# A change to a kernel

A Trainium2 kernel in Tile. Each change is traced through the code before it is run; then its result is given, and at the end why.

## The inputs

From the reference program:

~~~python
D_MODEL = 2048
BATCH = 1
SEQ = 128
DEPTH = 2
DEC_BATCH = 1
DEC_SEQ = 128
PAST_LEN = 128
GRID_W = 64
HEAD_DIM = 64
SHORT_W = 3
ATT_WIDTH = 3 * D_MODEL // 8
N_ATT_HEADS = ATT_WIDTH // HEAD_DIM
N_KV_HEADS = N_ATT_HEADS // 3
ATT_GROUP = N_ATT_HEADS // N_KV_HEADS
ATT_KV = N_KV_HEADS * HEAD_DIM
WINDOW = 128
BLOCK = 128
ROPE_THETA = 10000.0
NEG_INF = -1e30
HY_CH = D_MODEL // 4
HY_ORDER = 2
HY_N_FILT = HY_ORDER - 1
HY_BANDS = 16
HY_EMB = 1 + 2 * HY_BANDS
HY_FFN = 64
HY_MOD_SHIFT = 0.05
HY_DECAY_MIN = -math.log(1e-2) / 1.5
HY_DECAY_MAX = -math.log(1e-2) / 0.3
RWKV_WIDTH = D_MODEL - ATT_WIDTH - HY_CH
N_RWKV_HEADS = RWKV_WIDTH // HEAD_DIM
DECAY_LORA = 96
AAA_LORA = 96
GATE_LORA = 256
RWKV_GN_EPS = 64e-5
MIX_WIDTH = ATT_WIDTH + HY_CH + RWKV_WIDTH
D_FF = 4 * D_MODEL
N_MOD = 6
RMS_EPS = 1e-6
IN_WIDTHS = (ATT_WIDTH, ATT_KV, ATT_KV, (HY_ORDER + 1) * HY_CH, 3 * RWKV_WIDTH,
             2 * DECAY_LORA, 2 * AAA_LORA, GATE_LORA)
~~~

The reference program's inputs, by name, type and shape:

~~~text
x_prompt: float32 [1, 128, 2048]
x_sample: float32 [1, 128, 2048]
cache_k: float32 [1, 2, 128, 4, 64]
cache_v: float32 [1, 2, 128, 4, 64]
state_rwkv: float32 [1, 2, 2, 12, 64, 64]
c: float32 [1, 2048]
c_ctx: float32 [2048]
ada_w: float32 [2, 2048, 12288]
ada_b: float32 [2, 12288]
norm_w: float32 [2, 4, 2048]
w_in: float32 [2, 2048, 5760]
w_out: float32 [2, 2048, 2048]
attn_sink: float32 [2, 12]
hy_short_w: float32 [2, 3, 1536]
hy_f1: float32 [2, 33, 64]
hy_b1: float32 [2, 64]
hy_f2: float32 [2, 64, 64]
hy_b2: float32 [2, 64]
hy_f3: float32 [2, 64, 1024]
hy_decay: float32 [2, 1024]
hy_skip: float32 [2, 1, 512]
rw_short_w: float32 [2, 3, 2304]
rw_w0: float32 [2, 2, 768]
rw_w_up: float32 [2, 2, 96, 768]
rw_a0: float32 [2, 2, 768]
rw_a_up: float32 [2, 2, 96, 768]
rw_g_up: float32 [2, 256, 768]
rw_k_k: float32 [2, 768]
rw_k_a: float32 [2, 768]
rw_r_k: float32 [2, 12, 64]
rw_gn_w: float32 [2, 768]
rw_gn_b: float32 [2, 768]
mlp_w1: float32 [2, 2048, 8192]
mlp_w2: float32 [2, 8192, 2048]
~~~

## The kernel

This version passes the check below. Parts that the changes do not touch are left out, as marked.

~~~python
# ... lines 1 to 6 stand in the diff
F32 = mybir.dt.float32
F32R = mybir.dt.float32r
BF16 = mybir.dt.bfloat16
U8 = mybir.dt.uint8
AF = mybir.ActivationFunctionType
ALU = mybir.AluOpType
AX = mybir.AxisListType
D = 2048
KT = 16
# ... lines 16 to 23 left out
TWO_PI = 2.0 * math.pi
MAGIC = 1.5 * 2.0 ** 23
C_Q, C_K, C_V, C_HY, C_R, C_WA, C_G = 0, 768, 1024, 1280, 2816, 5120, 5504
def _shape_constants():
    c = {}
    c["ident"] = np.eye(128)
# ... lines 30 to 35 left out
    for b in range(3):
        for h in range(2):
            o6[64 * h:64 * h + 64, 6 * b + 2 * b + h] = 1
            s6[2 * b + h, 128 * b + 64 * h:128 * b + 64 * h + 64] = 1
# ... lines 40 to 48 stand in the diff
    c["ropec"] = np.concatenate([np.cos(ar)] * 2 + [np.cos(ac)] * 2, 1)
    c["ropes"] = np.concatenate([-np.sin(ar), np.sin(ar), -np.sin(ac), np.sin(ac)], 1)
    th = 2 * math.pi * ((t[:, None] * t[None, :]) % 256) / 256.0
    alt = (-1.0) ** t
# ... lines 53 to 88 left out
CLASSES = ((128, "t0"), (512, "t1"), (1024, "k1"), (2112, "k2"), (4096, "k4"))
class Pools:
    def __init__(self, pool, caps=None):
        self.pool, self.n, self.caps = pool, 0, caps
    def __call__(self, shape, dt=F32, tag=None, bufs=None):
        self.n += 1
        name = f"{tag or self.pool.name}_{self.n}"
        if self.caps and not bufs:
            size = int(np.prod(shape[1:])) * {U8: 1, BF16: 2}.get(dt, 4)
            tag = next(c for n, c in CLASSES if size <= n)
            bufs = self.caps[tag]
# ... lines 100 to 122 stand in the diff
        self.dr = Pools(es.enter_context(tc.tile_pool(name="dr", bufs=1, space=bass.MemoryType.DRAM)))
        self.side = Side()
        self.adaq = deque()
# ... lines 126 to 129 left out
    def late(self, ins, back=8):
        if len(self.anchors) > back:
            self.tc.add_manual_dep(ins.ins, self.anchors[-1 - back],
                                   mybir.DependencyInfo(mybir.DependencyClass.Sync, mybir.DependencyReason.DATA), reason="late")
        return ins
    def wide(self, tag):
        t = [[self.sb([128, 1024], F32, tag=tag) for h in range(2)] for g in range(2)]
        return [[t[g][c // 2][:, (c % 2) * 512:(c % 2 + 1) * 512] for c in range(4)] for g in range(2)]
    def load(self, out, in_, back=8):
        return self.late(self.nc.gpsimd.dma_start(out, in_), back)
    def zero(self, ap, back=8):
        return self.late(self.nc.gpsimd.memset(ap, 0.0), back)
    def sm(self):
        return self.ps([128, 512], F32, tag="sm", bufs=self.o["sm_bufs"])
    def mm(self):
        return self.ps([128, 1024], F32, tag="mm", bufs=self.o["mm_bufs"])
    def cst(self, name):
        o, n = COFF[name]
        return self.const[:, o:o + n]
    def split(self, src, shape, tag, bufs=None):
        nc = self.nc
        hi = self.sb(shape, F32R, tag=tag + "h", bufs=bufs)
        lo = self.sb(shape, F32R, tag=tag + "l", bufs=bufs)
# ... lines 153 to 155 left out
    def wload(self, src, nk, ncol):
        nc = self.nc
        t = [self.sb([128, 1024], dt, tag=tag, bufs=self.o[key]) for dt, tag, key in
             ((F32, "wr", "raw"), (F32R, "wh", "hi"), (F32R, "wl", "lo"))]
        raw, hi, lo = (x[:, 0:nk * ncol] for x in t)
        v = lambda x: x.rearrange("p (k c) -> p k c", k=nk)
        nc.sync.dma_start(v(raw), src.rearrange("(k p) c -> p k c", p=128))
        nc.scalar.copy(hi, raw)
        nc.vector.tensor_sub(lo, raw, hi)
        return v(hi), v(lo)
    def setup(self):
        nc, sb, A = self.nc, self.sb, self.A
        self.const = sb([128, CONST.shape[1]], F32, tag="const", bufs=1)
        nc.scalar.dma_start(self.const[:], A["const"])
        self.masks = sb([128, MASKS.shape[1]], U8, tag="masks", bufs=1)
# ... lines 171 to 173 left out
        self.ident = self.cst("ident")
# ... lines 175 to 177 left out
        self.x = self.wide("x")
# ... lines 179 to 182 left out
        th = sb([32, 128], F32, tag="cth")
        nc.scalar.activation(th[:], crow[:], AF.Tanh, scale=0.5)
        nc.vector.scalar_tensor_tensor(th[:], th[:], 1.0, crow[:], op0=ALU.add, op1=ALU.mult)
# ... lines 186 to 195 stand in the diff
    def params(self, l):
        nc, sb, A = self.nc, self.sb, self.A
        P = type("P", (), {})()
        groups = [
            [("rwsw", A["rw_short_w"][l].rearrange("w (b p) -> (w b) p", p=128), 54),
             ("hysw", A["hy_short_w"][l].rearrange("w (b p) -> (w b) p", p=128), 36),
             ("w0", A["rw_w0"][l].rearrange("d (b p) -> (d b) p", p=128), 12),
             ("a0", A["rw_a0"][l].rearrange("d (b p) -> (d b) p", p=128), 12),
             ("kk", A["rw_k_k"][l].rearrange("(b p) -> b p", p=128), 6),
             ("ka", A["rw_k_a"][l].rearrange("(b p) -> b p", p=128), 6)],
            [("rk", A["rw_r_k"][l].rearrange("h k -> (h k)").rearrange("(b p) -> b p", p=128), 6),
             ("gw", A["rw_gn_w"][l].rearrange("(b p) -> b p", p=128), 6),
             ("gb", A["rw_gn_b"][l].rearrange("(b p) -> b p", p=128), 6),
             ("nw0", A["norm_w"][l, 0].rearrange("(b p) -> b p", p=128), 16),
             ("nw2", A["norm_w"][l, 2].rearrange("(b p) -> b p", p=128), 16)],
            [("ab", A["ada_b"][l].rearrange("(b p) -> b p", p=128), 96)],
        ]
        for i, gr in enumerate(groups):
            n = sum(r for _, _, r in gr)
            rows = sb([n, 128], F32, tag=f"prow{i}")
# ... lines 216 to 221 left out
            pv = sb([128, n], F32, tag=f"pv{i}", bufs=2)
            nc.scalar.copy(pv[:], ps[:, 0:n])
            o = 0
            for nm, ap, r in gr:
                setattr(P, nm, pv[:, o:o + r])
                o += r
        P.hw = sb([128, 24], F32, tag="phw", bufs=2)
        nc.vector.tensor_scalar_mul(P.hw[:, 0:12], P.w0, 0.5)
        nc.vector.tensor_scalar_mul(P.hw[:, 12:24], P.a0, 0.5)
        P.kc = sb([128, 12], F32, tag="pkc", bufs=2)
        nc.vector.tensor_scalar_mul(P.kc[:, 0:6], P.ka, 0.5)
        nc.vector.tensor_scalar(P.kc[:, 6:12], P.ka, -0.5, 1.0, op0=ALU.mult, op1=ALU.add)
        P.sink = sb([128, 2 * NH], F32, tag="psink", bufs=2)
        nc.gpsimd.dma_start(P.sink[:, 0:NH], A["attn_sink"][l].partition_broadcast(128))
        nc.vector.tensor_scalar_mul(P.sink[:, NH:], P.sink[:, 0:NH], -1.0)
        P.mod = {i: sb([128, KT, 2], F32, tag=f"mod{i}", bufs=2) for i in (0, 1, 3, 4)}
        P.gate = {i: self.dr([2, D], F32, tag=f"gate{l}_{i}") for i in (2, 5)}
# ... lines 239 to 281 stand in the diff
        for i in vecs:
            for cg in range(4):
                self.adaq.append(((l, i, cg), self.ada_group(l, P, i, cg)))
    def ada_step(self, n):
        while n > 0 and self.adaq:
            try:
                next(self.adaq[0][1])
# ... lines 289 to 294 stand in the diff
    def rstd(self, parts, n):
        nc, sb = self.nc, self.sb
        s = sb([128, 1], F32, tag="rs1")
# ... lines 298 to 303 left out
    def sumsq(self, src, dst):
        j = self.sb([128, 512], BF16, tag="junk")
        self.nc.scalar.activation(j[:], src, AF.Square, accum_out=dst)
# ... lines 307 to 309 left out
    def norm(self, P, parts, isc, ish):
        nc, sb = self.nc, self.sb
        act = [(sb([128, 4, 256], F32R, tag="acth"), sb([128, 4, 256], F32R, tag="actl")) for c in range(4)]
        rst = [self.rstd(parts[g][:], D) for g in range(2)]
        for c in range(4):
            for g in range(2):
# ... lines 316 to 318 left out
                pv = ps[:].rearrange("p (a b) -> p a b", a=4)
# ... lines 320 to 329 left out
                hi = act[c][0][:, :, g * 128:(g + 1) * 128]
# ... lines 331 to 333 left out
    def ws(self, act, w, widths, ps):
        nc = self.nc
        ncol = sum(widths)
        nk = 2 if ncol > 256 else 4
        for kq in range(KT // nk):
            hi, lo = self.wload(w[kq * nk * 128:(kq + 1) * nk * 128, :], nk, ncol)
            for kk in range(nk):
                k = kq * nk + kk
                hh, hl = act[k // 4][0][:, k % 4, :], act[k // 4][1][:, k % 4, :]
                c0 = 0
                for b, wd in enumerate(widths):
                    o = ps[0:wd, b * 256:(b + 1) * 256]
                    h, lw = hi[:, kk, c0:c0 + wd], lo[:, kk, c0:c0 + wd]
                    m = nc.tensor.matmul(o, lhsT=h, rhs=hh, start=(k == 0 and b % 2 == 0), stop=False, skip_group_check=True)
                    if b == 0 and kk == 0:
                        self.anchors.append(m.ins.name)
                    nc.tensor.matmul(o, lhsT=h, rhs=hl, start=False, stop=False, skip_group_check=True)
# ... lines 351 to 372 stand in the diff
        v = ps.rearrange("p (g t) -> p g t", g=2)
        u = self.sb([128, 2, 128], F32, tag=tag, bufs=bufs)
        nc.scalar.activation(u[:], v, AF.Copy, scale=wv[:, nb + b:nb + b + 1])
        nc.vector.scalar_tensor_tensor(u[:, :, 1:], v[:, :, :-1], wv[:, b:b + 1], u[:, :, 1:], op0=ALU.mult, op1=ALU.add)
        nc.vector.scalar_tensor_tensor(u[:, :, :-1], v[:, :, 1:], wv[:, 2 * nb + b:2 * nb + b + 1], u[:, :, :-1], op0=ALU.mult, op1=ALU.add)
        return u
    def sin_(self, ps, bias, tag):
        nc, sb = self.nc, self.sb
# ... lines 381 to 383 left out
        nc.vector.tensor_scalar(n[:], x[:], 1.0 / TWO_PI, MAGIC, op0=ALU.mult, op1=ALU.add)
        nc.vector.tensor_scalar_sub(n[:], n[:], MAGIC)
        p1 = float(np.float32(6.28125))
        p2 = float(np.float32(TWO_PI - p1))
        nc.vector.scalar_tensor_tensor(x[:], n[:], -p1, x[:], op0=ALU.mult, op1=ALU.add)
# ... lines 389 to 394 left out
    def hyena_filter(self, l):
        nc, sb, A = self.nc, self.sb, self.A
# ... lines 397 to 410 left out
        ps = self.sm()
# ... lines 412 to 414 left out
        ps = self.sm()
# ... lines 416 to 428 left out
        hs = sb([128, 512], F32, tag="hhs")
# ... lines 430 to 434 left out
        for i, (m, src) in enumerate((("cosm", hs), ("sinm", hd), ("cosn", hs))):
# ... lines 436 to 441 left out
    def hyena(self, l, P, g0, z):
        nc, sb = self.nc, self.sb
        pz = [self.sm(), self.sm()]
        H = []
        for i in range(3):
            h = sb([128, 512], F32, tag=f"hH{i}")
            self.load(h[:], self.H[l][i])
            H.append(h)
        for j in range(4):
            for g in range(2):
                nc.tensor.transpose(pz[g][:, j * 128:(j + 1) * 128], z[j][:, g, :], self.ident)
            yield
        Y = []
        for g in range(2):
            zt = sb([128, 512], F32, tag="hzt")
            nc.scalar.copy(zt[:], pz[g][:])
            pa, pb = self.sm(), self.sm()
            nc.tensor.matmul(pa[:], lhsT=self.cst("cosm"), rhs=zt[:], start=True, stop=True)
            nc.tensor.matmul(pb[:], lhsT=self.cst("fb"), rhs=zt[:], start=True, stop=True)
            ya = sb([128, 512], F32, tag="hya")
            yb = sb([128, 512], F32, tag="hyb")
            t = sb([128, 512], F32, tag="hyt")
            t2 = sb([128, 512], F32, tag="hyt")
            nc.vector.tensor_mul(ya[:], pa[:], H[0][:])
            nc.vector.tensor_mul(t[:], pb[:], H[1][:])
            yield
            nc.vector.tensor_mul(t2[:], pa[:], H[1][:])
            nc.vector.tensor_mul(yb[:], pb[:], H[2][:])
            yield
            nc.vector.tensor_sub(ya[:], ya[:], t[:])
            nc.vector.tensor_add(yb[:], yb[:], t2[:])
            Y.append((ya, yb))
            yield
        for j in range(4):
            ps = self.sm()
            for g in range(2):
                o = ps[:, g * 128:(g + 1) * 128]
                nc.tensor.matmul(o, lhsT=Y[g][0][:, j * 128:(j + 1) * 128], rhs=self.cst("ia"), start=True, stop=False)
                nc.tensor.matmul(o, lhsT=Y[g][1][:, j * 128:(j + 1) * 128], rhs=self.cst("ib"), start=False, stop=True)
            f = sb([128, 256], F32, tag=f"o{6 + j}")
            nc.vector.tensor_mul(f[:], ps[:, 0:256], g0[j][:].rearrange("p g t -> p (g t)"))
            self.oT[6 + j] = f[:]
            if "oT" in self.dbg:
                self.dbg["oT"](6 + j, f)
            yield
    def attention(self, l, P, qk, v):
        nc, sb, A, O = self.nc, self.sb, self.A, self.O
# ... lines 489 to 512 left out
        for g in range(2):
            src = qk[0] if g == 0 else rq
# ... lines 515 to 518 left out
            nk = 128 * (g + 1)
# ... lines 520 to 534 left out
            for par in range(2):
                o = 64 * par
                for b0, hpb in (((0, 4), (4, 2)), ((0, 2), (2, 2), (4, 2)))[g]:
# ... lines 538 to 557 left out
                    for j in range(hpb):
                        for i in range(g + 1):
                            nc.tensor.transpose(ps[:, j * nk + i * 128:j * nk + (i + 1) * 128], pe[:, j, i * 128:(i + 1) * 128], self.ident)
                    pT = sb([128, hpb, nk], F32, tag="apT")
                    nc.scalar.copy(pT[:].rearrange("p j n -> p (j n)"), ps[:, 0:hpb * nk])
                    po = self.sm()
                    for j, h in enumerate(heads):
# ... lines 565 to 568 left out
                    for j in range(0, hpb, 2):
                        nc.scalar.copy(oa[(b0 + j) // 2][o:o + 64, :, g * 128:(g + 1) * 128],
                                       po[o:o + 64, j * 128:(j + 2) * 128].rearrange("p (b t) -> p b t", b=2))
                    yield
        for b in range(6):
            self.oT[b] = oa[b // 2][:, b % 2, :]
    def rwkv_init(self):
# ... lines 576 to 581 stand in the diff
        P.tw = sb([96, 512], F32, tag="rtw")
        P.ad = sb([96, 512], F32, tag="rad")
        nc.scalar.activation(P.tw[:], ps_wa[0:96, 0:512], AF.Tanh)
        nc.scalar.copy(P.ad[:], ps_wa[0:96, 512:1024])
    def rwkv_gate(self, ps_g, P):
        nc, sb = self.nc, self.sb
        P.sg = sb([128, 512], F32, tag="rsg")
        nc.scalar.activation(P.sg[:], ps_g[:, 0:512], AF.Tanh, scale=0.5)
        nc.vector.tensor_scalar(P.sg[:], P.sg[:], 0.5, 0.5, op0=ALU.mult, op1=ALU.add)
    def rwkv_state(self, l, P, bt):
        nc, sb, A = self.nc, self.sb, self.A
        P.S0 = sb([128, 2, 3, 64], F32, tag="rS0")
        for d in range(2):
            s = sb([64, 6, 64], F32, tag="rs0")
            self.load(s[:], A["state_rwkv"][0, l, d, 6 * bt:6 * bt + 6].rearrange("h v k -> v h k"))
            ps = self.sm()
# ... lines 598 to 600 left out
    def rwkv_kk(self, P, bt, k):
        nc, sb = self.nc, self.sb
        ps = self.sm()
        for bi in range(3):
            b = 3 * bt + bi
            sq = sb([128, 256], F32, tag="rsq")
# ... lines 607 to 612 left out
        P.inv = sb([6, 256], F32, tag="rinv2")
        nc.vector.reciprocal(P.inv[:], inv[:])
        yield
    def rwkv_stage1(self, l, P, bt, bi, r, k, v):
        nc, sb, A, R = self.nc, self.sb, self.A, self.R
        b = 3 * bt + bi
        fl = lambda t: t[:].rearrange("p g t -> p (g t)")
        cs = slice(b * 128, (b + 1) * 128)
# ... lines 621 to 624 left out
        ps = self.sm()
        for g in range(2):
            nc.tensor.transpose(ps[:, g * 128:(g + 1) * 128], v[:, g, :], self.ident)
        vT = sb([128, 2, 128], F32, tag="rvT")
        nc.scalar.copy(fl(vT), ps[:, 0:256])
        ps = self.sm()
# ... lines 631 to 637 left out
        ps = self.sm()
# ... lines 639 to 650 left out
        I = sb([128, 4, 129], F32, tag="rI")
# ... lines 652 to 654 left out
        ps = self.sm()
        nc.tensor.matmul(ps[:, 0:256], lhsT=self.cst("sel6")[0:6, 128 * bi:128 * bi + 128], rhs=P.inv[:], start=True, stop=True)
        kk = sb([128, 256], F32, tag="rkk")
# ... lines 658 to 660 left out
        ps = self.sm()
# ... lines 662 to 672 left out
        ZR = sb([128, 2, 2, 2, 128], F32, tag="rZR")
        KB = sb([128, 2, 2, 2, 128], F32, tag="rKB")
        g2 = lambda a: a.rearrange("p (g t) -> p g t", g=2)
# ... lines 676 to 684 left out
        ps = self.sm()
        for d in range(2):
            kf = sb([128, 2, 128], F32, tag="rkf")
            sc = (E[:, 0, 128:129], I[:, 2, 0:1])[d]
            nc.scalar.activation(kf[:], KB[:, d, 0, :, :], AF.Copy, scale=sc)
            for i in range(2):
                nc.tensor.transpose(ps[:, (2 * d + i) * 128:(2 * d + i + 1) * 128], kf[:, i, :], self.ident)
        KBt = sb([128, 2, 2, 128], F32, tag="rKBt")
        nc.scalar.copy(KBt[:].rearrange("p d i c -> p (d i c)"), ps[:])
        S0 = sb([128, 2, 2, 64], F32, tag="rS0s")
        self.zero(S0[:])
        for d in range(2):
            sc = (I[:, 1, 0:1], E[:, 3, 128:129])[d]
            for h in range(2):
                hs = slice(64 * h, 64 * h + 64)
                nc.scalar.activation(S0[hs, d, h, :], P.S0[hs, d, bi, :], AF.Copy, scale=sc[hs])
        yield
# ... lines 702 to 790 stand in the diff
                ps = self.sm()
                for i in range(2):
                    n = 2 * j + i
                    nc.tensor.matmul(ps[:, i * 256:(i + 1) * 256], lhsT=XD[:, d, n, :], rhs=LA[d][:, n, :], start=True, stop=True)
                    if j == 0:
                        nc.tensor.matmul(pB[:, (2 * d + i) * 64:(2 * d + i + 1) * 64], lhsT=XD[:, d, n, :], rhs=KBt[:, d, 1, 64 * i:64 * i + 64], start=True, stop=True)
                nc.scalar.copy(LA[d][:, 2 * j:2 * j + 2, :].rearrange("p i t -> p (i t)"), ps[:])
# ... lines 798 to 803 stand in the diff
            for d in range(2):
                for gh in range(4):
# ... lines 806 to 812 stand in the diff
        for gh in range(4):
            for d in range(2):
                nc.tensor.matmul(ps[:, gh * 64:(gh + 1) * 64], lhsT=LA[d][:, gh, 128:256], rhs=W[:, 4 * d + gh, :], start=(d == 0), stop=(d == 1))
        nc.vector.tensor_add(Y[:].rearrange("p i v -> p (i v)"), Y[:].rearrange("p i v -> p (i v)"), ps[:, 0:256])
        ps = self.sm()
        for d in range(2):
            for h in range(2):
                o = ps[0:64, (2 * d + h) * 64:(2 * d + h + 1) * 64]
                hs = slice(64 * h, 64 * h + 64)
                nc.tensor.matmul(o, lhsT=vT[:, 0, hs], rhs=KBt[:, d, 0, hs], start=True, stop=False)
                nc.tensor.matmul(o, lhsT=W[:, 4 * d + h, :], rhs=Bp[:, 2 * d + h, :], start=False, stop=True)
        sf = sb([64, 2, 2, 64], F32, tag="rsf")
        nc.scalar.copy(sf[:].rearrange("p d h c -> p (d h c)"), ps[0:64, 0:256])
# ... lines 826 to 828 left out
    def rwkv_out(self, l, P, bt):
        nc, sb, A = self.nc, self.sb, self.A
        mean = sb([128, 3, 4], F32, tag="rmn")
        var = sb([128, 3, 4], F32, tag="rvr")
        Yc = []
        for bi in range(3):
            Y = P.st[3 * bt + bi][3]
            nc.vector.reduce_sum(mean[:, bi, :], Y[:], axis=AX.X)
            nc.vector.tensor_scalar_mul(mean[:, bi, :], mean[:, bi, :], 1.0 / 64)
            yc = sb([128, 4, 64], F32, tag="rYc")
            nc.vector.tensor_sub(yc[:], Y[:], mean[:, bi, :].unsqueeze(2).to_broadcast([128, 4, 64]))
            sq = sb([128, 4, 64], F32, tag="rYs")
            nc.scalar.activation(sq[:], yc[:], AF.Square)
            nc.vector.reduce_sum(var[:, bi, :], sq[:], axis=AX.X)
            Yc.append(yc)
            yield
        nc.scalar.activation(var[:], var[:], AF.Sqrt, scale=1.0 / 64, bias=self.eps[:, 1:2])
        nc.vector.reciprocal(var[:], var[:])
        for bi in range(3):
            b = 3 * bt + bi
            yc = Yc[bi]
            nc.vector.tensor_mul(yc[:], yc[:], var[:, bi, :].unsqueeze(2).to_broadcast([128, 4, 64]))
            ps = self.sm()
            for g in range(2):
                nc.tensor.transpose(ps[:, g * 128:(g + 1) * 128], yc[:, 2 * g:2 * g + 2, :].rearrange("p h v -> p (h v)"), self.ident)
            gu = sb([128, 2, 128], F32, tag="rgu")
            self.load(gu[:], A["rw_g_up"][l, :, b * 128:(b + 1) * 128].rearrange("(k p) c -> p k c", p=128))
            pg = self.sm()
            for k in range(2):
                nc.tensor.matmul(pg[:, 0:256], lhsT=gu[:, k, :], rhs=P.sg[:, k * 256:(k + 1) * 256], start=(k == 0), stop=(k == 1))
            t = sb([128, 256], F32, tag=f"o{10 + b}")
            nc.scalar.activation(t[:], ps[:, 0:256], AF.Identity, scale=P.gw[:, b:b + 1], bias=P.gb[:, b:b + 1])
            nc.vector.tensor_add(t[:], t[:], P.st[b][4][:])
            nc.vector.tensor_mul(t[:], t[:], pg[:, 0:256])
            self.oT[10 + b] = t[:]
            if "oT" in self.dbg:
# ... lines 865 to 873 stand in the diff
            yield from self.rwkv_stage1(l, P, bt, bi, u["r", b], u["k", b], u["v", b])
        yield from self.rwkv_invert(P)
        for bi in range(3):
            yield from self.rwkv_stage2(l, P, bt, bi)
# ... lines 878 to 883 stand in the diff
            acc -= n
            self.ada_step(n)
    def mixer(self, l, P, act):
        nc, sb, A = self.nc, self.sb, self.A
        W = A["w_in"][l]
        lhs = [(act[k // 4][0][:, k % 4, :], act[k // 4][1][:, k % 4, :]) for k in range(KT)]
        self.rwkv_init()
        self.oT = {}
        P.st = {}
        u = {}
        o = self.o
        ada = o.get("ada_mix", 1.0)
        ps = self.mm()
        self.run(self.ws(act, W[:, C_WA:C_WA + 384], [96] * 4, ps), 1, ada)
        self.rwkv_lora(ps, P)
        ps = self.mm()
        self.run(self.ws(act, W[:, C_G:C_G + 256], [128] * 2, ps), o.get("sh", 4), ada)
        self.rwkv_gate(ps, P)
        def rkv(bt):
            for i, nm in ((1, "k"), (0, "r"), (2, "v")):
                ps = self.mm()
                c0 = C_R + 768 * i + 384 * bt
                self.run(self.ws(act, W[:, c0:c0 + 384], [128] * 3, ps), o.get("sr", 3), ada)
                for bi in range(3):
# ... lines 908 to 926 stand in the diff
            c0 = C_HY + 512 * i
            self.run(self.ws(act, W[:, c0:c0 + 512], [128] * 4, ps), o.get("sh", 4), ada)
            hy.append([self.conv(ps[:, j * 256:(j + 1) * 256], P.hysw, 12, 4 * i + j, f"hu{i}") for j in range(4)])
# ... lines 930 to 967 stand in the diff
        parts = [sb([128, 4], F32, tag="ssx") for g in range(2)]
        rst = [self.rstd(ss[g][:], D) for g in range(2)]
        if last:
            out = [self.O["y_prompt"][0], self.O["y_sample"][0]]
        else:
            self.nx += 1
            dt = self.dr([2, 128, D], F32, tag=f"xd{self.nx}")
            out = [dt[0], dt[1]]
        for c in range(4):
            for g in range(2):
                s = slice(c * 512, (c + 1) * 512)
                gb = sb([128, 512], F32, tag="gb")
                self.late(nc.sync.dma_start(gb[:], P.gate[i][g, s].partition_broadcast(128)), 2)
                xo = sb([128, 512], F32, tag="xo")
                self.late(nc.sync.dma_start(xo[:], self.xd[g][:, s]), 2)
                a = acc[g][c]
# ... lines 984 to 986 left out
                if not last:
                    self.sumsq(a, parts[g][:, c:c + 1])
        self.x, self.xd = acc, out
        return parts
    def mlp(self, l, P, act):
        nc, sb, A = self.nc, self.sb, self.A
# ... lines 993 to 999 stand in the diff
            self.run(self.ws(act, W1[:, fg * 512:(fg + 1) * 512], [128] * 4, ps), 1, ada)
            fh = sb([128, 4, 256], F32R, tag="fh")
            fl = [sb([128, 256], F32R, tag="fl") for j in range(4)]
            for h in range(2):
# ... lines 1004 to 1007 left out
                hi = fh[:, 2 * h:2 * h + 2, :].rearrange("p a b -> p (a b)")
                nc.scalar.copy(hi, t[:])
                for j in range(2):
                    js = slice(j * 256, (j + 1) * 256)
                    nc.vector.tensor_sub(fl[2 * h + j][:], t[:, js], hi[:, js])
            for j in range(4):
                f[4 * fg + j] = (fh[:, j, :], fl[j][:])
# ... lines 1015 to 1021 stand in the diff
                    if c == 0:
                        nc.scalar.copy(a, s)
                    else:
                        nc.vector.tensor_add(a, a, s)
                    if c == n - 1:
                        self.sumsq(a, ss[g][:, cg:cg + 1])
# ... lines 1028 to 1038 left out
        return acc, ss
    def build(self):
        self.setup()
        P = [None] * DEPTH
        P[0] = self.params(0)
        self.ada_push(0, P[0], (1, 0))
        for l in range(DEPTH):
            self.side.add(self.hyena_filter(l))
        parts = [self.sb([128, 4], F32, tag="ssx") for g in range(2)]
        for g in range(2):
            for c in range(4):
                self.sumsq(self.x[g][c], parts[g][:, c:c + 1])
# ... lines 1051 to 1057 stand in the diff
            act = self.norm(p, parts, 1, 0)
            acc, ss = self.mixer(l, p, act)
            self.ada_until(l, 2)
            parts = self.residual(p, 2, acc, ss)
            self.ada_until(l, 3)
            act = self.norm(p, parts, 4, 3)
            if l + 1 < DEPTH:
# ... lines 1065 to 1071 stand in the diff
                self.ada_until(l + 1, 0)
_INS = ['x_prompt', 'x_sample', 'cache_k', 'cache_v', 'state_rwkv', 'c', 'c_ctx', 'ada_w', 'ada_b', 'norm_w',
        'w_in', 'w_out', 'attn_sink', 'hy_short_w', 'hy_f1', 'hy_b1', 'hy_f2', 'hy_b2', 'hy_f3', 'hy_decay', 'hy_skip',
        'rw_short_w', 'rw_w0', 'rw_w_up', 'rw_a0', 'rw_a_up', 'rw_g_up', 'rw_k_k', 'rw_k_a', 'rw_r_k',
# ... lines 1076 to 1078 left out
def kernel(**inputs):
    import concourse.bacc as _bacc
    import concourse.tile as _tile
    from concourse.bass_utils import run_bass_kernel_spmd as _run
    nc = _bacc.Bacc("TRN2", target_bir_lowering=False, num_devices=1)
    arrays, A, O = {}, {}, {}
    host = {n: np.ascontiguousarray(inputs[n]) for n in _INS}
    host["const"], host["masks"] = CONST, MASKS
    for name, a in host.items():
        arrays[f"in_{name}_dram"] = a
        A[name] = nc.dram_tensor(f"in_{name}_dram", a.shape, mybir.dt.from_np(a.dtype), kind="ExternalInput").ap()
# ... lines 1090 to 1096 left out
~~~

## The check

Each version is built for the chip and then run in the instruction-level simulator with its race detector on. The run must end, and the outputs must be finite and agree with the reference within bounds. A version can fail by a data race, a semaphore race, a deadlock, NaN or inf, wrong values, a read of memory that it has not written, or a refusal by the build. The simulator fills memory that was never written with NaN and refuses most reads of bytes that still belong to an earlier tile. Tile gives a tile its slot at its first write; tiles of one tag take their slots in the order in which the code first writes them, while other ready work may be reordered; a deadlock over slots is found when the kernel is built.

## Change 1, to the kernel above

~~~diff
--- before.py
+++ after.py
@@ -1,6 +1,7 @@
 import math
 from collections import deque
 from contextlib import ExitStack
+from itertools import chain
 import numpy as np
 import concourse.bass as bass
 from concourse import mybir
@@ -40,9 +41,9 @@
     c["ones6"] = o6
     c["sel6"] = s6
     sel = np.zeros((128, 2))
-    sel[[0, 2, 4], 0] = 1
-    sel[[1, 3, 4], 1] = 1
-    c["sel5"] = sel
+    for j in range(4):
+        sel[32 * j, 0] = sel[32 * j + 1, 1] = 1
+    c["selq"] = sel
     t = np.arange(128)
     fr = 10000.0 ** (-np.arange(0, 32, 2) / 32.0)
     ar, ac = (t // 64)[:, None] * fr, (t % 64)[:, None] * fr
@@ -100,23 +101,24 @@
         return self.pool.tile(list(shape), dt, tag=tag or name, name=name, bufs=bufs or 1)
 class Side:
     def __init__(self):
-        self.q = deque()
-    def add(self, g):
-        self.q.append(g)
+        self.q, self.now = [], 0.0
+    def add(self, *gens):
+        self.q.append([chain(*gens), 0.0])
     def step(self, n):
-        while n > 0 and self.q:
+        while n > 0:
+            e = next((e for e in self.q if e[1] <= self.now), None)
+            if e is None:
+                return False
             try:
-                next(self.q[0])
+                e[1] = self.now + (next(e[0]) or 0)
                 n -= 1
             except StopIteration:
-                self.q.popleft()
-    def drain(self):
-        while self.q:
-            self.step(1000)
+                self.q.remove(e)
+        return True
 class Kern:
     def __init__(self, tc, es, A, O, opts=None):
         self.tc, self.nc, self.A, self.O = tc, tc.nc, A, O
-        self.o = dict(mm_bufs=2, sm_bufs=4, raw=5, hi=3, lo=3, t0=16, t1=8, k1=27, k2=15, k4=20)
+        self.o = dict(mm_bufs=2, sm_bufs=3, raw=5, hi=3, lo=3, t0=16, t1=8, k1=27, k2=15, k4=20)
         self.o.update(opts or {})
         self.sb = Pools(es.enter_context(tc.tile_pool(name="sb", bufs=1)), {c: self.o[c] for _, c in CLASSES})
         self.ps = Pools(es.enter_context(tc.tile_pool(name="ps", bufs=1, space=bass.MemoryType.PSUM)))
@@ -186,10 +188,9 @@
         nc.vector.tensor_scalar_mul(th[:], th[:], 0.5)
         ps = self.sm()
         nc.tensor.transpose(ps[:, 0:32], th[:], self.ident[0:32, 0:32])
-        self.cs = sb([128, KT, 4], F32R, tag="cs")
-        src = ps[:, 0:32].rearrange("p (c k) -> p k c", c=2)
-        nc.scalar.copy(self.cs[:, :, 0:2], src)
-        nc.vector.tensor_sub(self.cs[:, :, 2:4], src, self.cs[:, :, 0:2])
+        self.cs = sb([128, KT, 32], F32, tag="cs", bufs=1)
+        nc.gpsimd.memset(self.cs[:], 0.0)
+        nc.scalar.copy(self.cs[:, :, 0:2], ps[:, 0:32].rearrange("p (c k) -> p k c", c=2))
         for c in range(4):
             for g in range(2):
                 nc.scalar.dma_start(self.x[g][c], self.xd[g][:, c * 512:(c + 1) * 512])
@@ -239,43 +240,43 @@
         return P
     def ada_group(self, l, P, i, cg):
         nc, sb, A = self.nc, self.sb, self.A
-        ps = self.ps([128, 512], F32, tag="ada", bufs=1) if self.o.get("ada_ps") else self.sm()
+        ps = self.ps([128, 512], F32, tag="ada", bufs=1)
         c0 = i * D + cg * 512
         for kq in range(8):
-            hi, lo = self.wload(A["ada_w"][l, kq * 256:(kq + 1) * 256, c0:c0 + 512], 2, 512)
-            for kk in range(2):
-                k = 2 * kq + kk
-                nc.tensor.matmul(ps[0:4, :], lhsT=self.cs[:, k, :], rhs=hi[:, kk, :], start=(k == 0), stop=False)
-                nc.tensor.matmul(ps[0:4, :], lhsT=self.cs[:, k, :], rhs=lo[:, kk, :], start=False, stop=(k == 15))
-            yield
-        rows = sb([5, 512], F32, tag="arow")
-        nc.scalar.copy(rows[0:4, :], ps[0:4, :])
+            t = sb([128, 2, 512], F32, tag="wr", bufs=self.o["raw"])
+            nc.sync.dma_start(t[:], A["ada_w"][l, kq * 256:(kq + 1) * 256, c0:c0 + 512].rearrange("(k p) c -> p k c", p=128))
+            if kq % 2 == 0:
+                w = [t]
+            else:
+                w.append(t)
+                for j in range(4):
+                    nc.tensor.matmul(ps[32 * j:32 * j + 32, :], lhsT=self.cs[:, 2 * (kq - 1) + j, :], rhs=w[j // 2][:, j % 2, :],
+                                     start=(kq == 1), stop=(kq == 7))
+            yield
+        rows = sb([128, 512], F32, tag="arow")
+        nc.scalar.copy(rows[:], ps[:])
+        sel = self.cst("selq")
         if i in (2, 5):
-            nc.gpsimd.dma_start(rows[4:5, :], A["ada_b"][l:l + 1, c0:c0 + 512])
-            nwb = sb([5, 512], F32, tag="anw")
-            nc.gpsimd.dma_start(nwb[:], A["norm_w"][l, 1 if i == 2 else 3, cg * 512:(cg + 1) * 512].partition_broadcast(5))
-            nc.vector.tensor_mul(rows[:], rows[:], nwb[:])
-            p2 = self.sm()
-            nc.tensor.matmul(p2[0:2, :], lhsT=self.cst("sel5")[0:5, :], rhs=rows[:], start=True, stop=True)
+            bn = sb([2, 2, 512], F32, tag="anw")
+            nc.gpsimd.dma_start(bn[:, 0, :], A["ada_b"][l, c0:c0 + 512].partition_broadcast(2))
+            nc.gpsimd.dma_start(bn[:, 1, :], A["norm_w"][l, 1 if i == 2 else 3, cg * 512:(cg + 1) * 512].partition_broadcast(2))
+            nc.tensor.matmul(ps[0:2, :], lhsT=sel, rhs=rows[:], start=True, stop=True)
             g2 = sb([2, 512], F32, tag="ag2")
-            nc.scalar.copy(g2[:], p2[0:2, :])
+            nc.vector.tensor_add(g2[:], ps[0:2, :], bn[:, 0, :])
+            nc.vector.tensor_mul(g2[:], g2[:], bn[:, 1, :])
             nc.gpsimd.dma_start(P.gate[i][:, cg * 512:(cg + 1) * 512], g2[:])
         else:
-            p2 = self.sm()
-            pv = p2[:, 0:16].rearrange("p (a b) -> p a b", b=4)
+            pv = ps[:, 0:8].rearrange("p (j c) -> p j c", c=2)
             for j in range(4):
-                nc.tensor.transpose(pv[:, j, :], rows[0:4, j * 128:(j + 1) * 128], self.ident[0:4, 0:4])
-            t = sb([128, 4, 4], F32, tag="amt")
-            nc.scalar.copy(t[:], pv)
-            s = sb([128, 4, 2], F32, tag="ams")
-            nc.vector.tensor_add(s[:], t[:, :, 0:2], t[:, :, 2:4])
+                nc.tensor.matmul(pv[:, j, :], lhsT=rows[:, j * 128:(j + 1) * 128], rhs=sel, start=True, stop=True)
             b = P.ab[:, 16 * i + 4 * cg:16 * i + 4 * cg + 4].unsqueeze(2).to_broadcast([128, 4, 2])
             dst = P.mod[i][:, 4 * cg:4 * cg + 4, :]
             if i in (0, 3):
-                nc.vector.tensor_add(dst, s[:], b)
+                nc.vector.tensor_add(dst, pv, b)
             else:
+                s = sb([128, 4, 2], F32, tag="ams")
                 nw = (P.nw0 if i == 1 else P.nw2)[:, 4 * cg:4 * cg + 4].unsqueeze(2).to_broadcast([128, 4, 2])
-                nc.vector.tensor_add(s[:], s[:], b)
+                nc.vector.tensor_add(s[:], pv, b)
                 nc.vector.scalar_tensor_tensor(dst, s[:], 1.0, nw, op0=ALU.add, op1=ALU.mult)
         yield
     def ada_push(self, l, P, vecs):
@@ -289,6 +290,14 @@
                 n -= 1
             except StopIteration:
                 self.adaq.popleft()
+    def drain(self, done=lambda: False):
+        while self.side.q and not done():
+            if not self.side.step(1):
+                if self.adaq:
+                    self.ada_step(1)
+                    self.side.now += 0.2
+                else:
+                    self.side.now = min(e[1] for e in self.side.q)
     def ada_until(self, l, i):
         while any(k[0] == l and k[1] == i for k, _ in self.adaq):
             self.ada_step(1)
@@ -351,22 +360,21 @@
                     nc.tensor.matmul(o, lhsT=lw, rhs=hh, start=False, stop=(k == KT - 1), skip_group_check=True)
                     c0 += wd
             yield
-    def as_(self, lhs, w, ncol, ps):
+    def as_(self, lhs, ks, w, ncol, ps):
         nc = self.nc
         nk = 2 if ncol > 256 else 4
-        n = len(lhs)
-        for k0 in range(0, n, nk):
-            hi, lo = self.wload(w[k0 * 128:(k0 + nk) * 128, :], nk, ncol)
+        for i0 in range(0, len(ks), nk):
+            hi, lo = self.wload(w[ks[i0] * 128:(ks[i0] + nk) * 128, :], nk, ncol)
             for kk in range(nk):
-                k = k0 + kk
+                first, last = i0 + kk == 0, i0 + kk == len(ks) - 1
                 for g in range(2):
-                    hh, hl = (a[:, g * 128:(g + 1) * 128] for a in lhs[k])
+                    hh, hl = (a[:, g * 128:(g + 1) * 128] for a in lhs[ks[i0 + kk]])
                     o = ps[:, g * 512:g * 512 + ncol]
-                    m = nc.tensor.matmul(o, lhsT=hh, rhs=hi[:, kk, :], start=(k == 0), stop=False)
+                    m = nc.tensor.matmul(o, lhsT=hh, rhs=hi[:, kk, :], start=first, stop=False)
                     if g == 0 and kk == 0:
                         self.anchors.append(m.ins.name)
                     nc.tensor.matmul(o, lhsT=hh, rhs=lo[:, kk, :], start=False, stop=False)
-                    nc.tensor.matmul(o, lhsT=hl, rhs=hi[:, kk, :], start=False, stop=(k == n - 1))
+                    nc.tensor.matmul(o, lhsT=hl, rhs=hi[:, kk, :], start=False, stop=last)
             yield
     def conv(self, ps, wv, nb, b, tag, bufs=None):
         nc = self.nc
@@ -576,6 +584,13 @@
         R = self.R = type("R", (), {})()
         ar = self.sb([128, 1024], F32, tag="rMA", bufs=1)
         self.zero(ar[:], 0)
+        if not hasattr(self, "dout"):
+            self.dout = self.dr([2, 12, 128, 128], F32, tag="rdout")
+            for d in range(2):
+                for i in range(0, 12, 4):
+                    nc = self.nc
+                    self.late(nc.gpsimd.dma_start(self.dout[d, i:i + 4].rearrange("i s t -> s i t"), ar[:, 0:512].rearrange("p (i t) -> p i t", i=4)))
+        R.dout = self.dout
         R.MA = [[ar[:, 512 * d + 256 * i:512 * d + 256 * i + 256] for i in range(2)] for d in range(2)]
     def rwkv_lora(self, ps_wa, P):
         nc, sb = self.nc, self.sb
@@ -702,89 +717,90 @@
         LA = [sb([128, 4, 256], F32, tag="rLA") for d in range(2)]
         for d in range(2):
             self.zero(LA[d][:])
-        pG = self.sm()
-        pY = self.sm()
+        G = sb([128, 2, 4, 64], F32, tag="rG")
+        Y = sb([128, 4, 64], F32, tag="rY")
         mk = [self.masks[:, 0:256], self.masks[:, 256:512]]
         for g in range(2):
-            MAs = {}
-            for h in range(2):
-                hs = slice(64 * h, 64 * h + 64)
+            for d in range(2):
+                ps = [self.sm() for h in range(2)]
+                for i in range(2):
+                    for h in range(2):
+                        hs = slice(64 * h, 64 * h + 64)
+                        nc.tensor.matmul(ps[h][:, i * 256:(i + 1) * 256], lhsT=KB[hs, d, g, i, :],
+                                         rhs=ZR[hs, d, g, :, :].rearrange("p i t -> p (i t)"), start=True, stop=True)
+                for h in range(2):
+                    nc.vector.copy_predicated(R.MA[d][h], mk[d], ps[h][:, 0:256])
+                    nc.vector.copy_predicated(LA[d][:, 2 * g + h, :], mk[d], ps[h][:, 256:512])
+                yield
+            pg = self.sm()
+            first = True
+            for i in range(2):
                 for d in range(2):
-                    zr = ZR[hs, d, g, :, :].rearrange("p i t -> p (i t)")
-                    ps = self.sm()
-                    for i in range(2):
-                        nc.tensor.matmul(ps[:, i * 256:(i + 1) * 256], lhsT=KB[hs, d, g, i, :], rhs=zr, start=True, stop=True)
-                    MA = MAs[h, d] = R.MA[d][h]
-                    nc.vector.copy_predicated(MA, mk[d], ps[:, 0:256])
-                    nc.vector.copy_predicated(LA[d][:, 2 * g + h, :], mk[d], ps[:, 256:512])
-                    yield
-            for i, pp in ((0, pG), (1, pY)):
-                for d in range(2):
-                    o = pp[:, (2 * d + g) * 128:(2 * d + g + 1) * 128] if i == 0 else pp[:, g * 128:(g + 1) * 128]
-                    new = i == 0 or d == 0
+                    o = pg[:, d * 128:(d + 1) * 128] if i == 0 else pg[:, 256:384]
                     if g == 1:
-                        nc.tensor.matmul(o, lhsT=ZR[:, d, 1, i, :], rhs=S0[:, d, :, :].rearrange("p h v -> p (h v)"), start=new, stop=False, skip_group_check=True)
+                        nc.tensor.matmul(o, lhsT=ZR[:, d, 1, i, :], rhs=S0[:, d, :, :].rearrange("p h v -> p (h v)"), start=first, stop=False, skip_group_check=True)
+                        first = False
                     for h in range(2):
-                        nc.tensor.matmul(o[:, 64 * h:64 * h + 64], lhsT=MAs[h, d][:, 128 * i:128 * i + 128], rhs=vT[:, g, 64 * h:64 * h + 64],
-                                         start=(new and g == 0 and h == 0), stop=(i == 0 or d == 1), skip_group_check=True)
+                        nc.tensor.matmul(o[:, 64 * h:64 * h + 64], lhsT=R.MA[d][h][:, 128 * i:128 * i + 128], rhs=vT[:, g, 64 * h:64 * h + 64],
+                                         start=first, stop=(i == 0 or d == 1), skip_group_check=True)
+                        first = False
+            nc.scalar.copy(G[:, :, 2 * g:2 * g + 2, :], pg[:, 0:256].rearrange("p (d h v) -> p d h v", d=2, h=2))
+            nc.scalar.copy(Y[:, 2 * g:2 * g + 2, :], pg[:, 256:384].rearrange("p (h v) -> p h v", h=2))
             yield
         pD = self.sm()
         for i in range(4):
             nc.tensor.transpose(pD[:, i * 128:(i + 1) * 128], LA[1][:, i, 0:128], self.ident)
         DT = sb([128, 4, 128], F32, tag="rDT")
         nc.scalar.copy(DT[:].rearrange("p i t -> p (i t)"), pD[:])
-        G = sb([128, 8, 64], F32, tag="rG")
-        nc.scalar.copy(G[:].rearrange("p i v -> p (i v)"), pG[:])
-        Y = sb([128, 4, 64], F32, tag="rY")
-        nc.scalar.copy(Y[:].rearrange("p i v -> p (i v)"), pY[:, 0:256])
-        for q in range(4):
-            qs = slice(32 * q, 32 * q + 32)
-            r0 = 12 * q + 4 * bi
-            self.dma_s(R.din[r0:r0 + 4].rearrange("i s t -> s i t"), LA[0][qs, :, qs])
-            self.dma_s(R.din[48 + r0:48 + r0 + 4].rearrange("i s t -> s i t"), DT[qs, :, qs])
+        nc.gpsimd.dma_start(R.din[0, 4 * bi:4 * bi + 4].rearrange("i s t -> s i t"), LA[0][:, :, 0:128])
+        nc.gpsimd.dma_start(R.din[1, 4 * bi:4 * bi + 4].rearrange("i s t -> s i t"), DT[:])
         yield
         for q in range(4):
             qs = slice(32 * q, 32 * q + 32)
             for d in range(2):
                 nc.gpsimd.memset(LA[d][qs, :, qs], 0.0)
         P.st[b] = (vT, KBt, G, Y, bv, LA)
-    def dma_s(self, out, in_):
-        self.nc.gpsimd.dma_start(out, in_)
     def rwkv_invert(self, P):
         nc, sb, R = self.nc, self.sb, self.R
         X0 = sb([112, 1024], F32, tag="rX")
         self.zero(X0[32:64, :])
-        for d in range(2):
-            self.dma_s(X0[64 * d:64 * d + 48, :], R.din[48 * d:48 * d + 48].rearrange("i s t -> i (s t)"))
-        yield
+        yield self.o.get("w0", 2)
+        for d in range(2):
+            for q in range(4):
+                qs = slice(32 * q, 32 * q + 32)
+                r0 = 64 * d + 12 * q
+                nc.sync.dma_start(X0[r0:r0 + 12, :].rearrange("i (s t) -> i s t", s=32), R.din[d, :, qs, qs])
+        yield self.o.get("w1", 2)
         X = X0[:].rearrange("p (j i) -> p j i", j=32)
+        ni = self.o.get("ni", 3)
         for k in range(1, 31):
             n = 31 - k
             t = sb([112, 256], F32, tag="rkt")
             tv = t[:, 0:k * n].rearrange("p (j i) -> p j i", j=k)
             nc.vector.tensor_mul(tv, X[:, 0:k, k:k + 1].to_broadcast([112, k, n]), X[:, k:k + 1, k + 1:].to_broadcast([112, k, n]))
             nc.vector.tensor_add(X[:, 0:k, k + 1:], X[:, 0:k, k + 1:], tv)
-            if k % 3 == 0:
-                yield
+            if k % ni == 0:
+                yield self.o.get("wi", 1)
         Xo = sb([112, 1024], F32, tag="rXo")
         self.zero(Xo[32:64, :])
         nc.vector.tensor_copy(Xo[0:48, :].rearrange("p (i j) -> p i j", i=32), X[0:48].rearrange("p j i -> p i j"))
         nc.vector.tensor_copy(Xo[64:112, :], X0[64:112, :])
         nc.gpsimd.memset(Xo[:, 0:1024:33], 1.0)
-        self.dma_s(R.dout[:].rearrange("i s t -> i (s t)"), Xo[:])
-        yield
+        yield self.o.get("w2", 1)
+        for d in range(2):
+            for q in range(4):
+                qs = slice(32 * q, 32 * q + 32)
+                r0 = 64 * d + 12 * q
+                nc.sync.dma_start(R.dout[d, :, qs, qs], Xo[r0:r0 + 12, :].rearrange("i (s t) -> i s t", s=32))
+        yield self.o.get("w3", 2)
     def rwkv_stage2(self, l, P, bt, bi):
         nc, sb, R = self.nc, self.sb, self.R
         b = 3 * bt + bi
         vT, KBt, G, Y, bv, LA = P.st[b]
         XD = sb([128, 2, 4, 128], F32, tag="rXD")
-        self.zero(XD[:])
-        for d in range(2):
-            for q in range(4):
-                qs = slice(32 * q, 32 * q + 32)
-                r0 = 64 * d + 12 * q + 4 * bi
-                self.dma_s(XD[qs, d, :, qs], R.dout[r0:r0 + 4].rearrange("i s t -> s i t"))
-        yield
+        for d in range(2):
+            nc.sync.dma_start(XD[:, d, :, :], R.dout[d, 4 * bi:4 * bi + 4].rearrange("i s t -> s i t"))
+        yield self.o.get("w4", 2)
         pB = self.sm()
         for d in range(2):
             for j in range(2):
@@ -798,6 +814,7 @@
                 yield
         Bp = sb([128, 4, 64], F32, tag="rBp")
         nc.scalar.copy(Bp[:].rearrange("p i c -> p (i c)"), pB[:, 0:256])
+        G = G[:].rearrange("p d i v -> p (d i) v")
         W = G
         for it in range(3):
             ps = self.sm()
@@ -806,7 +823,7 @@
                     i = 4 * d + gh
                     nc.tensor.matmul(ps[:, i * 64:(i + 1) * 64], lhsT=LA[d][:, gh, 0:128], rhs=W[:, i, :], start=True, stop=True)
             W2 = sb([128, 8, 64], F32, tag="rW")
-            nc.vector.tensor_add(W2[:].rearrange("p i v -> p (i v)"), G[:].rearrange("p i v -> p (i v)"), ps[:])
+            nc.vector.tensor_add(W2[:], G, ps[:].rearrange("p (i v) -> p i v", i=8))
             W = W2
             yield
         ps = self.sm()
@@ -865,9 +882,10 @@
                 self.dbg["oT"](10 + b, t)
             yield
     def rwkv_batch(self, l, P, bt, u):
+        while any((n, b) not in u for n in "rkv" for b in range(3 * bt, 3 * bt + 3)):
+            yield 1
         self.rwkv_state(l, P, bt)
-        self.R.din = self.dr([96, 32, 32], F32, tag=f"rdin{l}{bt}")
-        self.R.dout = self.dr([112, 32, 32], F32, tag=f"rdout{l}{bt}")
+        self.R.din = self.dr([2, 12, 128, 128], F32, tag="rdin")
         yield from self.rwkv_kk(P, bt, {b: u["k", b] for b in range(3 * bt, 3 * bt + 3)})
         for bi in range(3):
             b = 3 * bt + bi
@@ -878,6 +896,7 @@
     def run(self, gen, side=0, ada=0.0):
         acc = 0.0
         for _ in gen:
+            self.side.now += 1
             self.side.step(side)
             acc += ada
             n = int(acc)
@@ -908,19 +927,17 @@
                     b = 3 * bt + bi
                     u[nm, b] = self.conv(ps[:, bi * 256:(bi + 1) * 256], P.rwsw, 18, 6 * i + b, "ru_" + nm)
         rkv(0)
-        self.side.add(self.rwkv_batch(l, P, 0, u))
+        self.side.add(self.rwkv_batch(l, P, 0, u), self.rwkv_out(l, P, 0), self.rwkv_batch(l, P, 1, u), self.rwkv_out(l, P, 1))
+        rkv(1)
         qk = [sb([128, 1024], F32, tag="aqk") for g in range(2)]
         v = [sb([128, 256], F32, tag="av") for g in range(2)]
         for c0, n in ((0, 512), (512, 512), (1024, 256)):
             ps = self.mm()
-            self.run(self.as_(lhs, W[:, c0:c0 + n], n, ps), o.get("sq", 3), ada)
+            self.run(self.as_(lhs, range(KT), W[:, c0:c0 + n], n, ps), o.get("sq", 3), ada)
             for g in range(2):
                 dst = qk[g][:, c0:c0 + n] if c0 < 1024 else v[g][:]
                 nc.scalar.copy(dst, ps[:, g * 512:g * 512 + n])
         self.side.add(self.attention(l, P, qk, v))
-        self.side.add(self.rwkv_out(l, P, 0))
-        rkv(1)
-        self.side.add(self.rwkv_batch(l, P, 1, u))
         hy = []
         for i in (1, 2, 0):
             ps = self.mm()
@@ -930,38 +947,30 @@
             if i == 2:
                 for j in range(4):
                     nc.vector.tensor_mul(hy[1][j][:], hy[1][j][:], hy[0][j][:])
-        self.side.q.appendleft(self.hyena(l, P, hy[2], hy[1]))
-        if True:
-            while any(k not in self.oT for k in range(10)):
-                self.side.step(1)
-        oS = {}
-        def split_out(ks):
+        self.side.add(self.hyena(l, P, hy[2], hy[1]))
+        acc = self.wide("acc")
+        ss = [sb([128, 4], F32, tag="sso") for g in range(2)]
+        phases = ([0, 1, 2, 3, 4, 5, 10, 11], [6, 7, 8, 9], [12, 13, 14, 15])
+        for ph, ks in enumerate(phases):
+            self.drain(lambda: all(k in self.oT for k in ks))
+            lh = {}
             for k in ks:
-                if k % 4 == 0:
-                    self.os = [sb([128, 4, 256], F32R, tag="osh"), sb([128, 4, 256], F32R, tag="osl")]
-                h, lw = (t[:, k % 4, :] for t in self.os)
-                nc.scalar.copy(h, self.oT[k])
-                nc.vector.tensor_sub(lw, self.oT[k], h)
-                oS[k] = (h, lw)
-        split_out(range(10))
-        Wo = A["w_out"][l]
-        acc = self.wide("acc")
-        for cg in range(4):
-            ps = self.mm()
-            self.run(self.as_([oS[k] for k in range(10)], Wo[0:1280, cg * 512:(cg + 1) * 512], 512, ps), o.get("so", 6), ada)
-            for g in range(2):
-                nc.scalar.copy(acc[g][cg], ps[:, g * 512:(g + 1) * 512])
-        self.side.add(self.rwkv_out(l, P, 1))
-        self.side.drain()
-        split_out(range(10, 16))
-        ss = [sb([128, 4], F32, tag="sso") for g in range(2)]
-        for cg in range(4):
-            ps = self.mm()
-            self.run(self.as_([oS[k] for k in range(10, 16)], Wo[1280:, cg * 512:(cg + 1) * 512], 512, ps), 0, ada)
-            for g in range(2):
-                a = acc[g][cg]
-                nc.vector.tensor_add(a, a, ps[:, g * 512:(g + 1) * 512])
-                self.sumsq(a, ss[g][:, cg:cg + 1])
+                if k % 2 == 0:
+                    h, lw = (sb([128, 2, 256], F32R, tag=t) for t in ("osh", "osl"))
+                nc.scalar.copy(h[:, k % 2, :], self.oT[k])
+                nc.vector.tensor_sub(lw[:, k % 2, :], self.oT[k], h[:, k % 2, :])
+                lh[k] = (h[:, k % 2, :], lw[:, k % 2, :])
+            for cg in range(4):
+                ps = self.mm()
+                self.run(self.as_(lh, ks, A["w_out"][l][:, cg * 512:(cg + 1) * 512], 512, ps), o.get("so", 6), ada)
+                for g in range(2):
+                    a, s = acc[g][cg], ps[:, g * 512:(g + 1) * 512]
+                    if ph == 0:
+                        nc.scalar.copy(a, s)
+                    else:
+                        nc.vector.tensor_add(a, a, s)
+                    if ph == 2:
+                        self.sumsq(a, ss[g][:, cg:cg + 1])
         return acc, ss
     def residual(self, P, i, acc, ss, last=False):
         nc, sb = self.nc, self.sb
@@ -993,7 +1002,7 @@
         W1, W2 = A["mlp_w1"][l], A["mlp_w2"][l]
         acc = self.wide("acc")
         ss = [sb([128, 4], F32, tag="sso") for g in range(2)]
-        ada = self.o.get("ada_mlp", 0.4)
+        ada = self.o.get("ada_mlp", 0.3)
         f = {}
         def m1(fg):
             ps = self.mm()
@@ -1015,7 +1024,7 @@
         def m2(c, n):
             for cg in range(4):
                 ps = self.mm()
-                self.run(self.as_([f[16 * c + k] for k in range(16)], W2[c * 2048:(c + 1) * 2048, cg * 512:(cg + 1) * 512], 512, ps), 1, ada)
+                self.run(self.as_([f[16 * c + k] for k in range(16)], range(KT), W2[c * 2048:(c + 1) * 2048, cg * 512:(cg + 1) * 512], 512, ps), 1, ada)
                 for g in range(2):
                     a = acc[g][cg]
                     s = ps[:, g * 512:(g + 1) * 512]
@@ -1051,7 +1060,7 @@
         while self.adaq:
             self.ada_step(1)
             self.side.step(1)
-        self.side.drain()
+        self.drain()
         for l in range(DEPTH):
             p = P[l]
             self.ada_push(l, p, (2, 4, 3, 5))
@@ -1065,7 +1074,7 @@
                 P[l + 1] = self.params(l + 1)
                 self.ada_push(l + 1, P[l + 1], (1, 0))
             acc, ss = self.mlp(l, p, act)
-            self.side.drain()
+            self.drain()
             self.ada_until(l, 5)
             parts = self.residual(p, 5, acc, ss, last=(l == DEPTH - 1))
             if l + 1 < DEPTH:
~~~

### Trace

**1. The hunks, in order.**
- `sel5` becomes `selq`, with rows 32j and 32j+1.
- `Side` becomes a timed list with `now`.
- `sm_bufs` goes from 4 to 3; `cs` becomes [128,16,32] F32.
- `ada_group` uses its own PSUM tag `ada`, raw F32 weights under `wr`, four row quadrants, `arow` [128,512], `anw` [2,2,512].
- `drain` moves into `Kern`; `as_` takes `ks`.
- `rwkv_init` zeroes a DRAM `dout`; `din`/`dout` become [2,12,128,128].
- Stage 1 accumulates G and Y through `pg`; stage 2 loads XD whole.
- `mixer` queues one RWKV chain, and splits `w_out` into three phases with `osh`/`osl` of [128,2,256].

**2. PSUM space.** `mm` is 1024 F32 = 2 banks, times 2 = 4. `sm` takes 3 and `ada` 1. The total is 8 banks, which is all of PSUM and fits.

**3. Ada arithmetic.** At kq=1, j=0..3 cover k=0..3 into rows 32j..32j+31 with `start=(kq == 1)`; kq=7 covers k=12..15 and stops. The Trainium skill puts the zero region of a first matmul at bank × written quadrants, so the four starts do not clear each other. `selq` sums rows 0,32,64,96 and 1,33,65,97. `rows[:]` is copied before `ps` is overwritten. `cs` is zeroed before its two live columns are copied, so all 128 rows are finite. The values close.

**4. pg flags.** For g=0 the first matmul (i=0,d=0,h=0) has `first` true, and all later ones write disjoint or already started columns of that bank. For g=1 the S0 matmul starts and the rest add. Columns 256:384 have clear bits, overwrite first and then add over d. This is the one-start idiom for a shared bank.

**5. DRAM dout.** The zero store covers i=0,4,8 on both d, all 128×128, before the diagonal 32×32 blocks are written. XD reads four i of one d, so off-diagonal bytes are zeros. `din` block reads `R.din[d, :, qs, qs]` give 12 rows of 32×32, matching `X0[r0:r0+12]`. Row i=4·bi+gh of quadrant q lands at 12q+i, and the same map is used on the way out.

**6. Slot classes.** `Pools` gives every tile of the `sb` pool without `bufs` the tag of its size class: `tag = next(c for n, c in CLASSES if size <= n)`. Sizes from 1025 to 2112 bytes share `k2`, with 15 slots. `osh`/`osl` were [128,4,256] (4096 B, `k4`) and are now 2·256·4 = 2048 B, so they move into `k2`. Phase 0 has 8 keys: 4 pairs, 8 tiles, all live until the last `as_` of cg=3. What else holds `k2` then?

**7. How far is the RWKV chain at phase 0?** Counting one unit of `now` per `run` trip: rkv(1) is 3×8 = 24 units, the q/k/v runs 8+8+4 = 20, the hyena runs 24; in all 68 after the chain is queued.
- Batch 0 stage 1 has at least 8 visible yields per block and 14 in all, 42 for the three blocks; at 3 per unit, about 14 units.
- Invert costs 2+2+10+1+2 = 17 units, since each `yield ... "wi", 1` blocks until `now` advances.
- Stage 2 is 2 units of wait plus about 8 steps per block, near 14 units; `rwkv_out` takes 2. Batch 0 ends near unit 47.
- Batch 1 at 4 steps per unit ends stage 1 near 58; invert runs to about 75.

So phase 0 opens at about 68 with batch 1 in invert. Its three blocks sit in `P.st` with KBt ([128,2,2,128], 2048 B) and G ([128,2,4,64], 2048 B): 6 `k2` slots. `P.sg` (2048 B) is kept for `rwkv_out` of bt=1: 1 slot. Some yields are in omitted lines, so the unit number is an estimate.

**8. k2 during phase 0.** The three `oa` tiles go as their halves are split. After the fourth pair the holders are 8 osh/osl + 6 + 1 = 15, which is every slot. In the first trips of phase 0 the waits of the chain let `hyena` start, and its three `hH` tiles (2048 B, `k2`) need first writes. Stage 2 also needs `rW` (2048 B). They cannot be had until osh/osl are freed: G and KBt wait for stage 2, which needs `rW`, and sg waits for `rwkv_out`. Does cg=3 still arrive, with other ready work moving past?

**9. The ada stream closes the path.** `ada` is 1.0 in the mixer: one `ada_step` per trip. Pushed vectors (2,4,3,5) give 16 groups of 9 steps = 144. Trips before phase 0 are 8+4+24+24+20+24 = 104, so the queue is not empty. Groups 0..10 end at step 99; group 11 issues its tail at step 108, the 4th of phase 0's 16 trips. That tail is `rows = sb([128, 512], ..."arow")`, 2048 B and `k2`, first written by `nc.scalar.copy(rows[:], ps[:])`. Tiles of one tag are first written in code order, so it stands behind `hH`, which has no slot. The `ada` bank (`bufs=1`) is therefore not released.

**10. Then wr.** Group 12 begins at trip 5. Its matmuls need the `ada` bank, yet its `wr` loads proceed: trips 5, 6, 7, 8, 9 load five tiles, none read. `raw=5`, so the tag shared with `wload` is full. At trip 10 `as_` (cg=2) needs `wr` for its weights and gets none. Hence cg=3 never runs, osh/osl are never released, `k2` never yields a slot, `arow` is never written: a closed cycle. Reordering does not help, because each link is a slot or data dependency or the code order of first writes within one tag. The former ada code took `wr` only through `wload`, whose hi/lo copies release it, and osh lay in `k4`.

**11. Does an error in step 7 undo this?** If batch 1 were three slots further on, `hH` would take those three and `arow` would still find none, with `rW` competing too. Only a chain almost finished at phase 0 would escape. If stage 1 were unfinished, tw, ad and S0 (1536 B) would occupy `k2` in place of KBt/G.

**12. sm at 3.** `hyena` holds pz ×2 over a yield, and stage 2 holds `pB` while asking for `ps`. Should they interleave there, pz[0] is freed by a `k2` write of `hzt` that stands behind `rW`, which needs `ps`. That is a second possible cycle, dependent on interleaving.

**13. Weighing.** Values, PSUM flags and DRAM layout close. The slot cycle k2 → ada bank → wr → as_ → osh is expected from the printed counts, with uncertainty only over omitted yields. The build should find a deadlock over slots.

Verdict before the run: it deadlocks (chance of passing: 27 in 100).

### Result

The version deadlocked.

~~~text
DeadlockException: Deadlock detected!
Tile ada_254_6172 (needed by I-6195, InstMatmult from kernel.py::253) is waiting for a slot of tag 'ada' of pool 'ps' (bufs=1); all of that tag's slots are held by ada_232_5636.
Tile hH0_952_5971 (needed by I-5972, InstDMACopy from kernel.py::141) is waiting for a slot of tag 'k2' of pool 'sb' (bufs=15); all of that tag's slots are held by osh_938_5917, osh_940_5923, osh_942_5929, osh_944_5935, osl_939_5918, osl_941_5924, osl_943_5930, osl_945_5936, rG_727_4367, rG_771_4681, rG_807_4948, rKBt_723_4355, rKBt_767_4669, rKBt_803_4936, rsg_230_1181.
Tile wr_1013_6314 (needed by I-6317, InstDMACopy from kernel.py::164) is waiting for a slot of tag 'wr' of pool 'sb' (bufs=5); all of that tag's slots are held by wr_1001_6220, wr_1005_6240, wr_1012_6312, wr_992_6173, wr_996_6193.
If the tiles on a line above must be live at the same time, raise bufs= for their tag or give some of them another tag.
  line 1101, in kernel: with _tile.TileContext(nc) as tc:
~~~

## Trying a fix

Steps 8 to 10 found it: eight `osh`/`osl`, three `rG`, three `rKBt` and `rsg` fill the 15 `k2` slots, so `hH0` waits; `ada_254` and `wr_1013` stall behind it. Four-key `osh`/`osl` tiles return to `k4`, adding no SBUF.

~~~diff
--- before.py
+++ after.py
@@ -955,10 +955,10 @@
             self.drain(lambda: all(k in self.oT for k in ks))
             lh = {}
-            for k in ks:
-                if k % 2 == 0:
-                    h, lw = (sb([128, 2, 256], F32R, tag=t) for t in ("osh", "osl"))
-                nc.scalar.copy(h[:, k % 2, :], self.oT[k])
-                nc.vector.tensor_sub(lw[:, k % 2, :], self.oT[k], h[:, k % 2, :])
-                lh[k] = (h[:, k % 2, :], lw[:, k % 2, :])
+            for n, k in enumerate(ks):
+                if n % 4 == 0:
+                    h, lw = (sb([128, 4, 256], F32R, tag=t) for t in ("osh", "osl"))
+                nc.scalar.copy(h[:, n % 4, :], self.oT[k])
+                nc.vector.tensor_sub(lw[:, n % 4, :], self.oT[k], h[:, n % 4, :])
+                lh[k] = (h[:, n % 4, :], lw[:, n % 4, :])
             for cg in range(4):
                 ps = self.mm()
~~~

Phase 0 now takes four `k4` tiles and no `k2` slot, leaving eight of 15 for `hH`, the other `hyena` tiles and `arow`. In `k4`, `acc` 4, `LA` 6, the split 4 and about five transients come to about 19 of 20. With `so` at 6, `hyena` should end during the waits before stage 2 takes `pB`, so step 12's `sm` cycle looks unlikely. Left-out lines and a race after the build remain risks; passing is somewhat likelier than not. Chance of passing: 66 in 100.

The patched version passed the check.

The run confirms that this one edit removes the deadlock and that the check's values, races and slots hold; the patched version was not run on a chip. The patch cures the fault for the check, adds no waits by hand, and gives up only the change's two-key `osh`/`osl` tiles, so slots come back four keys at a time. The forecast's `k4` total and its `sm` argument rest partly on left-out lines, and the run shows neither.

## Why change 1 failed

The deciding rule comes from `Pools` and the stated slot order: every tile of the `sb` pool without `bufs` shares its size class, and a class is one tag, first written in code order, so a waiting tile holds back later ones of any name. Before the change, four-key `osh`/`osl` tiles lay in `k4`, and the ada loads went through `wload`, whose own copies release `wr`, though only while the matmuls give back the `wh` and `wl` slots, three each; step 10 leaves out that condition.

On a chip. The build stops while the instructions are being ordered, so no program exists and nothing reaches a chip.

The trace in hindsight. Steps 6 and 8 hold in what decides the `k2` line. Step 4 is inexact, without effect: for g=1 not all the rest add, since the `S0` matmul of d=1 finds clear bits in columns 128:256 and overwrites, as in columns 256:384. Step 8 decided it, and its count is the holder list item for item.

Steps 9 and 10 account for the other two lines of the message, though that `arow` is the link to the `ada` bank stays likely, since no line names it. The trip counts, 104 before phase 0 and step 108 for the tail, hold on recount; the exact trip is not shown. Step 7 rested partly on left-out yields; three `rG` and three `rKBt` show that all three blocks of batch 1 had written these tiles and that none had finished stage 2. Step 8's remark on `oa` rests on left-out lines.

Step 12's second cycle did not occur: the patched version keeps `sm_bufs=3` and those `hyena` lines, and it built. The order that it fears would still have to be recounted if `so` or the waits of the chain change.

To carry over. When a change resizes a tile in a pool that picks its tag by size, recompute the class and count every live holder of the new one. Then check whether a stream that shares another tag, here `wr`, can fill it with loads whose reader is blocked.
